# A change to a kernel

A Trainium2 kernel in raw Bass. Each change is traced through the code before it is run; then its result is given, and at the end why.

## The inputs

From the reference program:

~~~python
D_MODEL = 1024
BATCH = 1
SEQ = 512
DEPTH = 2
CTX_LEN = 256
GRID_W = 64
N_EVEN = (DEPTH + 1) // 2
N_ODD = DEPTH // 2
N_MOD = 9
D_FF = 2816
NORM_EPS = 1e-6
NEG_INF = -1e30
ROPE_BASE = 10000.0
NA_HEADS = 8
NA_HD = 64
NA_WIN_H = 8
NA_WIN_W = 16
NA_QB_W = 16
NA_KB_W = NA_QB_W + NA_WIN_W
NA_PROJ = 3 * NA_HEADS * NA_HD
DN_HEADS = 4
DN_DK = 128
DN_DV = 128
DN_CONV = 5
DN_CHUNK = 64
DN_QKV = DN_HEADS * (2 * DN_DK + DN_DV)
DN_PROJ = DN_QKV + DN_HEADS * DN_DV + 4 * DN_HEADS
EVEN_PROJ = NA_PROJ + DN_PROJ
EVEN_MIX_W = NA_HEADS * NA_HD + DN_HEADS * DN_DV
SWA_HEADS = 16
SWA_KV_HEADS = 4
SWA_HD = 64
SWA_WINDOW = 128
SWA_BLOCK = 128
ODD_PROJ = (SWA_HEADS + 2 * SWA_KV_HEADS) * SWA_HD
ODD_MIX_W = SWA_HEADS * SWA_HD
kernel_name = "hybrid_na_deltanet_swa_prefix_dit"
_drawn_inputs = setup_inputs
def setup_inputs(seed: int = 0) -> dict:
    key = jax.random.key(seed)
    ks = jax.random.split(key, 20)
    f32 = jnp.float32
    def nrm(k, shape, fan_in, gain=1.0):
        return jax.random.normal(k, shape, f32) * (gain * fan_in ** -0.5)
    dt = jnp.exp(jax.random.uniform(ks[14], (N_EVEN, 2, DN_HEADS), f32, math.log(1e-3), math.log(1e-1)))
    return {
        "x": jax.random.normal(ks[0], (BATCH, SEQ, D_MODEL), f32),
        "c": jax.random.normal(ks[1], (BATCH, D_MODEL), f32),
        "ctx": jax.random.normal(ks[2], (BATCH, CTX_LEN, D_MODEL), f32),
        "c_ctx": jax.random.normal(ks[3], (D_MODEL,), f32),
        "ada_w": nrm(ks[4], (DEPTH, D_MODEL, N_MOD * D_MODEL), D_MODEL, 0.5),
        "ada_b": 0.02 * jax.random.normal(ks[5], (DEPTH, N_MOD * D_MODEL), f32),
        "norm_g": 1.0 + 0.02 * jax.random.normal(ks[6], (DEPTH, 3, D_MODEL), f32),
        "ffn_w_up": nrm(ks[7], (DEPTH, 2, D_MODEL, 2 * D_FF), D_MODEL),
        "ffn_w_down": nrm(ks[8], (DEPTH, 2, D_FF, D_MODEL), D_FF),
        "even_w_in": nrm(ks[9], (N_EVEN, D_MODEL, EVEN_PROJ), D_MODEL),
        "even_w_out": nrm(ks[10], (N_EVEN, EVEN_MIX_W, D_MODEL), EVEN_MIX_W),
        "na_rpb": 0.1 * jax.random.normal(ks[11], (N_EVEN, NA_HEADS, 2 * NA_WIN_H - 1, 2 * NA_WIN_W - 1), f32),
        "dn_conv_w": nrm(ks[12], (N_EVEN, DN_CONV, DN_QKV), DN_CONV),
        "dn_a_log": jnp.log(jax.random.uniform(ks[13], (N_EVEN, 2, DN_HEADS), f32, 1.0, 16.0)),
        "dn_dt_bias": dt + jnp.log(-jnp.expm1(-dt)),
        "dn_norm_w": 1.0 + 0.02 * jax.random.normal(ks[15], (N_EVEN, DN_DV), f32),
        "odd_w_in": nrm(ks[16], (N_ODD, D_MODEL, ODD_PROJ), D_MODEL),
        "odd_w_out": nrm(ks[17], (N_ODD, ODD_MIX_W, D_MODEL), ODD_MIX_W),
        "swa_sink": jax.random.normal(ks[18], (N_ODD, SWA_HEADS), f32),
        "final_norm_g": 1.0 + 0.02 * jax.random.normal(ks[19], (D_MODEL,), f32),
    }
def setup_inputs(seed=0):
    import zlib
    import numpy as np
    out = dict(_drawn_inputs(seed))
    spreads = {}
    factors = {'norm_g': 7.243,
     'na_rpb': 23.609,
     'dn_norm_w': 8.0,
     'swa_sink': 8.0,
     'final_norm_g': 8.127}
    for name, (base, spread) in spreads.items():
        noise = np.random.default_rng([zlib.crc32(name.encode()), seed]).standard_normal(out[name].shape)
        drawn = base * np.exp(spread * noise) if base else spread * noise
        out[name] = __import__('jax').numpy.asarray(drawn.astype(out[name].dtype))
    for name, factor in factors.items():
        out[name] = (out[name] * factor).astype(out[name].dtype)
    return out
~~~

## The kernel

This version passes the check below. Parts that the changes do not touch are left out, as marked.

~~~python
import numpy as np
import concourse.bass as bass
from concourse import mybir
from contextlib import ExitStack
D = 1024
T_LAT, T_CTX = 512, 256
T = T_LAT + T_CTX
P = 128
KD = D // P
DEPTH = 2
N_MOD = 9
D_FF = 2816
# ... lines 13 to 16 left out
NA_HEADS, DN_HEADS, SWA_HEADS, SWA_KV = 8, 4, 16, 4
HD = 64
GRID_W, ROWS = 64, T_LAT // 64
NA_PROJ = 3 * NA_HEADS * HD
# ... lines 21 to 28 left out
NEG = -1e30
# ... lines 30 to 38 left out
def ffn_products(layer, f):
    items = []
    j = 0
    for part, n in enumerate(PARTS):
# ... lines 43 to 47 left out
def insert_before(items, match, extra):
    at = next(i for i, x in enumerate(items) if x[:len(match)] == match)
# ... lines 50 to 52 left out
def ada_plan(items):
    plan = {}
    def over(chosen, chunks):
        for c, chunk in enumerate(chunks):
            plan.setdefault(chosen[len(chosen) * c // len(chunks)], []).append(chunk)
    at = [i for i, x in enumerate(items) if x[0] in ("gate", "up", "down") and x[1:3] == (0, 0)][FUSED:]
    n = next(k for k, i in enumerate(at) if items[i][0] == "down")
    over(at[:n], ada_chunks(0, [2]))
    over(at[n:-2], ada_chunks(0, range(3, N_MOD)))
    over([i for i, x in enumerate(items) if x[0] in ("gate", "up", "down") and x[1:3] == (0, 1)][:-2],
# ... lines 63 to 70 left out
    if mixers:
        s += odd_products()
    s += late(5, ffn_products(1, 1)) + [("norm", 6)]
    return s
SCAN = [[4, 5, 0, 1, 2, 3], [5, 4, 3, 2, 1, 0]]
STEPS = T // P
LEVELS = 7
# ... lines 78 to 84 stand in the diff
        late = units[k - PT_LAG:k - PT_LAG + 1] if k >= PT_LAG else []
        items += [("PT", u) for u in late]
        items += [("S", u) for u in units[k:k + 1]]
        items += [("O", u) for u in late]
    return items
def group_of(u):
    return u // 4 if u < 24 else 6 + (u - 24) // 2
def first_of_group(u):
    return u % (4 if u < 24 else 2) == 0
def last_of_group(u):
    return u % (4 if u < 24 else 2) == (3 if u < 24 else 1)
def even_products():
    s = [("proj", 0, w, i) for w in ("dq", "dk", "dv") for i in range(4)] + [("proj", 0, "ab", 0)]
    s = s[:1] + [("norm", 1)] + s[1:]
    s += [("proj", 0, "z", 0), ("abt",)] + [("proj", 0, "z", i) for i in range(1, 4)]
# ... lines 100 to 123 stand in the diff
    s = []
    order = [("proj", 1, w, i) for w, n in (("k", 2), ("q", 8)) for i in range(n)]
    for i, x in enumerate(order):
        s.append(x)
        if i == 0:
            s.append(("norm", 4))
        else:
            s.append(("rope", i - 1))
        if i == 1:
            s += [("proj", 1, "v", 0), ("proj", 1, "v", 1)]
# ... lines 134 to 137 left out
def weight_slots(items):
    out = []
    for x in items:
        if x[0] in ("gate", "up", "out", "proj"):
            out.append((x, KD, 16 if x[2] == "ab" else P))
        elif x[0] == "down":
            out.append((x, PARTS[x[3]], P))
    return out
def build(nc, a, out, items):
# ... lines 147 to 149 left out
    slot_of = {x: n for n, (x, _, _) in enumerate(slots)}
    slot_at = np.concatenate([[0], np.cumsum([P * k * w for _, k, w in slots])]).tolist()
    number = {x: i for i, x in enumerate(items)}
    plan = ada_plan(items)
    ada_order = ada_chunks(0, [0]) + [c for i in sorted(plan) for c in plan[i]]
    ada_no = {c: n for n, c in enumerate(ada_order)}
    term_no = {c[:2]: n for n, c in enumerate([c for c in ada_order[ADA_FIRST:] if c[2] == KD - 1])}
    on_dve = lambda n: 2 * n
    norm_no = {x: i for i, x in enumerate([x for x in items if x[0] == "norm"])}
    glu_no = {x[1:]: i for i, x in enumerate([x for x in items if x[0] == "up"])}
    no = {kind: {x: i for i, x in enumerate([x for x in items if x[0] == kind])} for kind in {x[0] for x in items}}
    conv_no = {x: i for i, x in enumerate([x for x in items if x[0] == "proj" and x[2] in ("dq", "dk", "dv")])}
    stage_no = {x: i for i, x in enumerate([x for x in items if x[0] == "proj" and x[2] in ("z", "nq", "nk", "nv")])}
    odd_no = {x: i for i, x in enumerate([x for x in items if x[0] == "proj" and x[1] == 1])}
    pt_act_no = {x: i + 1 for i, x in enumerate([x for x in items if x[0] == "PT" and not 16 <= x[1] < 24])}
    proj_order = [x for x in items if x[0] == "proj" and x[1] == 0]
    res_no = {x: i for i, x in enumerate([x for x in items if x[0] in RESIDUAL])}
# ... lines 167 to 184 left out
    with ExitStack() as ctx:
        def sb(name, shape, dt=f32):
            return ctx.enter_context(nc.sbuf_tensor(name, shape, dt))
        def sem(name):
            return ctx.enter_context(nc.semaphore(name))
# ... lines 190 to 200 left out
        ident = sb("ident", [P, P])
        eps = sb("eps", [P, 1])
        rows = sb("rows", [P, 40])
# ... lines 204 to 233 left out
        o_acc = db("o_acc", [P, STEPS, 4 * P])
        masks = db("masks", [P, 4 + 2 * LEVELS, P])
        cacc = [db(f"cacc{i}", [P, T]) for i in range(2)]
        n_small = STEPS * 8
        ab, decay, beta, gc, eg, nbe, kdec, egl = (db(n, [P, STEPS, 16 if n == "ab" else 8])
                                               for n in ("ab", "g", "beta", "gc", "eg", "nbe", "kdec", "egl"))
        sp_a, sp_e, ea = db("sp_a", [P, STEPS, 8]), db("sp_e", [P, STEPS, 8]), db("ea", [P, 8])
# ... lines 241 to 244 left out
        nv = vb("nv", [P, 4, T])
# ... lines 246 to 254 left out
        sw_k, sw_vt = ob("sw_k", [P, 2, T]), ob("sw_vt", [P, STEPS, 2 * P])
# ... lines 256 to 266 left out
        dE, dEM, dEQ, dA, dAT, dQS = ([wb(f"{n}{i}", [P, 4, P]) for i in range(4)] for n in ("dE", "dEM", "dEQ", "dA", "dAT", "dQS"))
        guard.close()
        dX, dY, dN, dQK = dEM, dE, dA, dEQ
        dVb, dKd, dVn = dX, dN, dAT
        dS = [cacc[d][:, 0:4 * P].rearrange("p (h e) -> p h e", e=P) for d in range(2)]
        zt = [t[:, 0:4 * P] for t in (std, sumsq, sq[0], sq[1])]
        o_square = [rstd[:, 1 + P * hd:1 + P * hd + P] for hd in range(4)]
        l2_flat = o_acc[:, :, :].rearrange("p t c -> p (t c)")
        l2_sq = [l2_flat[:, T * i:T * i + T] for i in range(2)]
        l2_root, l2_inverse = l2_flat[:, 2 * T:3 * T], l2_flat[:, 3 * T:4 * T]
        m8 = ada_w[2][:, 0:6 * P].rearrange("p (b r c k) -> p b r c k", b=3, r=ROWS, c=4)
        bias_raw = [ada_w[i][:, 0:4 * P].rearrange("p (a r c k) -> p a r c k", a=2, r=ROWS, c=4) for i in range(2)]
        bias_out = [ada_w[i][:, 4 * P:8 * P] for i in range(2)]
# ... lines 280 to 285 stand in the diff
        bias_hbm = nc.dram_tensor("bias_hbm", (3, NA_HEADS, ROWS, 16, ROWS, 32), f32, kind="Internal").ap()
        psum = ctx.enter_context(nc.psum_tensor("psum", [P, 4096], f32))
        x_loaded, c_loaded, const_loaded = [sem(f"x_loaded{i}") for i in range(KD)], sem("c_loaded"), sem("const_loaded")
        c_cols_loaded, terms_loaded = sem("c_cols_loaded"), sem("terms_loaded")
        scale_loaded = [sem(f"scale_loaded{i}") for i in range(KD)]
        c_cols_ready, scale_one_set, start_gain, start_shift = (sem(n) for n in
            "c_cols_ready scale_one_set start_gain start_shift".split())
        start_product_done = sem("start_product_done")
        raw_loaded = [sem(f"raw_loaded{i}") for i in range(RAW_SLOTS)]
        start_loaded = [sem(f"start_loaded{i}") for i in range(ADA_FIRST)]
        ada_loaded = [sem(f"ada_loaded{i}") for i in range(ADA_BUFS)]
        ada_summed = sem("ada_summed")
        ada_biased = sem("ada_biased")
        hi_split, lo_split = sem("hi_split"), sem("lo_split")
        product_done = sem("product_done")
        sc_ready, eps_set = sem("sc_ready"), sem("eps_set")
        mod_ready = sem("mod_ready")
        squared, sq_summed, std_ready, rstd_ready = sem("squared"), sem("sq_summed"), sem("std_ready"), sem("rstd_ready")
        silu_done, glu_done, a_hi, a_lo = sem("silu_done"), sem("glu_done"), sem("a_hi"), sem("a_lo")
        h_updated = sem("h_updated")
        late_hi, late_lo, shift_hi, shift_lo = sem("late_hi"), sem("late_lo"), sem("shift_hi"), sem("shift_lo")
        ones_set, scaled, conv_biased, ab_biased = sem("ones_set"), sem("scaled"), sem("conv_biased"), sem("ab_biased")
        (conv_centre, conv_tap, convolved, staged, l2_squared, l2_std, l2_inv, l2_done, ab_read, gate_chain, gates_ready,
         cum_read, cum_scaled) = (sem(n) for n in
            "conv_centre conv_tap convolved staged l2_squared l2_std l2_inv l2_done ab_read gate_chain gates_ready cum_read cum_scaled".split())
        (dif_done, decay_ready, em_ready, eq_ready, lmat_done, a_ready, at_ready, qk_ready, x1_ready, y1_ready, n_ready, y_ready,
         x_ready, vb_ready, kd_ready, r_ready, qs_ready, vn_ready, s_ready, o_part, o_ready) = (sem("dn_" + n) for n in
            "dif_done decay_ready em_ready eq_ready lmat_done a_ready at_ready qk_ready x1_ready y1_ready n_ready y_ready x_ready vb_ready kd_ready r_ready qs_ready vn_ready s_ready o_part o_ready".split())
# ... lines 314 to 319 stand in the diff
        rpb_loaded, rpb_scaled, rpb_stored, bias_masked, bias_zeroed = (sem(n) for n in
            "rpb_loaded rpb_scaled rpb_stored bias_masked bias_zeroed".split())
        raw_bias_loaded = [sem(f"raw_bias_loaded{i}") for i in range(2)]
        bias_stored = [sem(f"bias_stored{i}") for i in range(2)]
        sink_scaled, sink_set, wmask_loaded = sem("sink_scaled"), sem("sink_set"), sem("wmask_loaded")
        (max_done, neg_max, exp_done, p0_normed, p1_normed, pt_act, pt_dve, inv_done, y_hi, y_lo, v_read, odd_read, rope_mul,
         rope_done) = (sem("at_" + n) for n in
            "max_done neg_max exp_done p0_normed p1_normed pt_act pt_dve inv_done y_hi y_lo v_read odd_read rope_mul rope_done".split())
        abs_done = sem("dn_abs_done")
        spilled_by = [sem(f"spilled_by{i}") for i in range(2)]
        out_ready, out_stored = sem("out_ready"), [sem(f"out_stored{i}") for i in range(2)]
        def work(x):
            return 2 * (x[1] % 2) + x[2]
        def group(x):
            return 2 * x[1] + x[2]
        def released(x):
            kind = x[0]
            n = no[kind][x] + 1
            if x in scaled_no:
                return [(scaled, scaled_no[x] + 1)]
            if kind == "start":
                return [(start_gain, KD)]
            if kind in RESIDUAL:
                return [(h_updated, res_no[x] + 1)]
            if kind == "dnV" and x[1] == LAST:
                return [(vb_ready, n)]
            if kind == "dnK":
                return [(r_ready, group(x) - 1), (qs_ready, group(x) - 1)]
            if kind == "S":
                return [(max_done, 2 * x[1] + 2)]
            if kind == "O":
                return [(y_lo, group_of(x[1]) + 1)]
            if kind == "PT":
# ... lines 353 to 358 stand in the diff
                      "cum": cum_read, "dnA": lmat_done, "dnN": n_ready, "dnY": y_ready, "dnX": x_ready, "dnV": kd_ready,
                      "dnU": vn_ready, "dnO": o_ready, "dny": dny_read, "vt": v_read, "rope": rope_done, "abt": ab_read}[kind], n)]
        place, turn = {}, 0
# ... lines 362 to 368 stand in the diff
                place[x] = (4 + 2 * x[2], 1 if kind == "dnU" or x[:2] == ("dnO", LAST) else 2)
            elif kind == "dny":
                place[x] = (5 + 2 * (DNY.index(x[1]) % 2), 1)
            elif x[:2] == ("vt", 0):
                place[x] = (2 - 2 * (x[2] % 2), 2)
            elif kind == "S":
                place[x] = (0, 4) if x[1] >= 24 else (2 * (x[1] % 2), 2)
            elif kind == "PT":
                place[x] = (4, 3 if x[1] >= 24 else 2 if x[1] < 16 else 1)
            elif kind == "O":
                place[x] = (7 if x[1] >= 24 else 6 + group_of(x[1]) % 2, 1)
            elif kind in ("vt", "start"):
                place[x] = (6 if kind == "start" else 4, 2)
            else:
                place[x] = (2 * (turn % 4), 2)
                turn += x != ("norm", 0)
        tenants, before = {}, {}
        for x in items:
            banks = range(place[x][0], sum(place[x]))
            before[x] = list(dict.fromkeys(tenants[b] for b in banks if b in tenants))
            if x[0] == "O":
                mine = [y for y in before[x] if y[0] == "O" and (y[1] < 24) == (x[1] < 24)]
                if mine:
                    before[x] = [("O", 4 * group_of(x[1]) - 5)] if x[1] < 24 else [("O", 24 + 2 * (group_of(x[1]) - 6) - 3)]
                    before[x] = [y for y in before[x] if first_of_group(x[1]) and y in number and (y[1] < 24) == (x[1] < 24)]
                x = next(("O", u) for u in range(x[1], 56) if last_of_group(u))
            tenants.update({b: x for b in banks})
        def banks_of(x):
            return psum[:, 512 * place[x][0]:512 * sum(place[x])]
        def start_bank(k):
            return banks_of(("start",))[:, 512 * (k % 2):512 * (k % 2) + 2]
        def segs_of(x):
# ... lines 401 to 404 left out
            return [LAT] if x[:2] == ("out", 1) or x[:3] == ("proj", 1, "q") else [LAT, CTX]
        def x_before(*match):
            at = next(i for i, x in enumerate(items) if x[:len(match)] == match)
# ... lines 408 to 469 left out
        def scores(x, a_):
            pair = banks_of(x)
# ... lines 472 to 502 left out
        def per_head(t, tile, d):
            return t[:, tile, 4 * d:4 * d + 4].unsqueeze(2).to_broadcast([P, 4, P])
# ... lines 505 to 523 left out
        U, STRICT, LEVEL = [0, 1], [2, 3], [4, 4 + LEVELS]
        def pair4(pair, half):
            return pair[:, 512 * half:512 * half + 512].rearrange("p (h s) -> p h s", s=P)
        block = ctx.enter_context(nc.Block())
        @block.sync
        def _(sp):
# ... lines 530 to 547 left out
            for dst, src in ((mean_w, "mean_w"), (ones_w, "ones_w"), (ident, "ident"), (dn_w, "dn_w")):
                sp.dma_start(dst[:, :], a[src]).then_inc(const_loaded, 16)
            sp.dma_start(rows[:, :], a["rows"].to_broadcast([P, 40])).then_inc(const_loaded, 16)
# ... lines 551 to 563 left out
                o, i = divmod(n, 4)
                sp.dma_start(ada_w[n % 2][:, 0:4 * P].rearrange("p (a k) -> p a k", a=2),
                             bias_hbm[o, 2 * i:2 * i + 2].rearrange("h r c a k -> (r c) h (a k)")).then_inc(raw_bias_loaded[n % 2], 16)
            def store_bias(n):
                o, i = divmod(n, 4)
                sp.wait_ge(bias_masked, n + 1)
                sp.dma_start(bias_final[o, i], bias_out[n % 2]).then_inc(bias_stored[n % 2], 16)
# ... lines 571 to 576 stand in the diff
                for w in range(2):
                    sp.dma_start(nqk[:, w, :, cols], scratch[4 + 4 * w:8 + 4 * w, :, cols].rearrange("k p t -> p k t")) \
                        .then_inc(nqk_loaded, 16)
            asked = [ADA_FIRST]
            def load_ada(last):
                upto = ADA_FIRST + sum(len(plan[i]) for i in plan if i <= last)
                for n in range(asked[0], upto):
# ... lines 584 to 586 left out
            for x in items:
                load_ada(number[x] if x[0] == "norm" and norm_no[x] else number[x] - ADA_LAG)
                if x in slot_of:
                    load_raw(slot_of[x] + (RAW_LEAD if x[0] == "proj" and x[1] == 0 else 0))
                if x[0] in ("gate", "up") and x[1:3] == (0, 0) and "dnA" in no:
# ... lines 592 to 597 left out
                    elif windows and x[5] >= 10:
                        if x[5] == 10 and x[0] == "gate":
                            sp.wait_ge(table_made, 16 * 16)
                        for wnd in windows[:8]:
                            window(*wnd)
                        windows = windows[8:]
# ... lines 604 to 609 stand in the diff
                    for q in range(len(zt)):
                        load_z(q)
                if x == ("dnO", LAST - 1, 1):
                    sp.wait_ge(product_done, number[("dnK", LAST - 1, 1)] + 1)
                    for cols in (slice(P, 3 * P), slice(4 * P, 6 * P)):
                        load_nv(cols)
                        load_nqk(cols)
                if x == ("dnV", LAST, 1):
                    sp.wait_ge(product_done, number[x] + 1)
                    for cols in (slice(0, P), slice(3 * P, 4 * P)):
                        load_nv(cols)
                if x == ("dnK", LAST, 1):
                    sp.wait_ge(product_done, number[x] + 1)
                    for cols in (slice(0, P), slice(3 * P, 4 * P)):
                        load_nqk(cols)
                    for q in range(len(zt), STEPS):
                        sp.wait_ge(dny_read, q - len(zt) + 1)
                        load_z(q)
                if x[0] == "proj" and x[1] == 0:
                    k = proj_order.index(x) - 12
                    if k == 0:
                        sp.wait_ge(bias_made, 16 * 3 * ROWS * NA_HEADS)
                        sp.wait_ge(ada_summed, on_dve(ADA_FIRST + sum(len(c) for i, c in plan.items() if i < number[x])))
# ... lines 633 to 646 left out
                if x == ("proj", 1, "k", 0):
                    sp.wait_ge(h_updated, res_no[x_before("proj", 1)] + 1)
# ... lines 649 to 659 left out
        def _(pool):
# ... lines 661 to 664 left out
            def split_up_to(n_slots):
                while done[0] < min(n_slots, len(slots)):
# ... lines 667 to 670 left out
                    nc.gpsimd.tensor_tensor(wl[n % SPLIT_SLOTS][:, 0:k * w], raw[n % RAW_SLOTS][:, 0:k * w],
                                            wh[n % SPLIT_SLOTS][:, 0:k * w].bitcast(f32), ALU.subtract).then_inc(lo_split, 1)
# ... lines 673 to 676 left out
            for x in items:
# ... lines 678 to 682 left out
                if x[0] == "dnA":
# ... lines 684 to 687 left out
                    nc.gpsimd.tensor_tensor(dEM[b][:, :, :], dE[b][:, :, :], over_heads(STRICT[d]), ALU.mult).then_inc(em_ready, 1)
                    nc.gpsimd.tensor_tensor(dEQ[b][:, :, :], dE[b][:, :, :], over_heads(U[d]), ALU.mult).then_inc(eq_ready, 1)
# ... lines 690 to 715 left out
                if x[0] == "S":
                    u = x[1]
                    if u >= 24:
# ... lines 719 to 725 left out
                        nc.gpsimd.tensor_copy(prob_o[u % PROBS][:, :, 0:1], sink8[:, 2 * t:2 * t + 2].unsqueeze(2)).then_inc(sink_set, 1)
# ... lines 727 to 731 left out
        def _(act):
            done = [0]
            def split_up_to(n_slots):
                while done[0] < min(n_slots, len(slots)):
# ... lines 736 to 738 left out
                    if n >= SPLIT_SLOTS:
                        act.wait_ge(product_done, number[slots[n - SPLIT_SLOTS][0]] + 1)
# ... lines 741 to 762 left out
            def y_high(x):
                u = x[1]
                act.wait_ge(product_done, number[x] + 1)
# ... lines 766 to 789 left out
            def conv_silu(c):
                if 0 <= c < 12:
                    act.wait_ge(conv_tap, 4 * c + 4)
                    nc.scalar.activation(dqkv[:, c // 4, c % 4, :], cacc[c % 2][:, :], ACT.Silu).then_inc(convolved, 1)
# ... lines 794 to 865 left out
            def gates():
# ... lines 867 to 872 left out
                nc.scalar.activation(ea[:, :], rows[:, 0:8], ACT.Exp).then_inc(gate_chain, 1)
                nc.scalar.activation(beta[:, :, :], ab[:, :, 8:16], ACT.Sigmoid).then_inc(gate_chain, 1)
            act.dma_start(c_cols[:, :, :], a["c_cols"]).then_inc(c_cols_loaded, 16)
            act.dma_start(cb[:, :, :].rearrange("p v k -> p (v k)"), a["cs"].to_broadcast([P, 2 * D])).then_inc(c_loaded, 16)
# ... lines 877 to 891 left out
            for x in items:
# ... lines 893 to 910 left out
                elif x[0] == "l2":
# ... lines 912 to 915 left out
                    nc.scalar.activation(l2_root, banks_of(x)[:, 0:T], ACT.Sqrt, bias=eps[:, :]).then_inc(l2_std, 1)
                elif x[0] == "cum":
# ... lines 918 to 921 left out
                    act.wait_ge(cum_scaled, 2)
                    nc.scalar.activation(kdec[:, :, :], kdec[:, :, :], ACT.Exp).then_inc(cum_scaled, 1)
                elif x[0] == "dnA":
                    d, n, b = x[2], group(x), work(x)
                    act.wait_ge(dif_done, n + 1)
                    nc.scalar.activation(dE[b][:, :, :], dE[b][:, :, :], ACT.Abs).then_inc(abs_done, 1)
                    act.wait_ge(abs_done, n + 1)
                    nc.scalar.activation(dE[b][:, :, :], dE[b][:, :, :], ACT.Exp, scale=-1.0).then_inc(decay_ready, 1)
                elif x[0] == "dnT":
                    act.wait_ge(product_done, i + 1)
                    nc.scalar.activation(dAT[work(x)][:, :, :], pair4(banks_of(x), 0), ACT.Copy).then_inc(at_ready, 1)
                elif x[0] == "dnY":
                    act.wait_ge(product_done, i + 1)
                    nc.scalar.activation(dY[work(x)][:, :, :], pair4(banks_of(x), 0), ACT.Copy).then_inc(y_ready, 1)
# ... lines 936 to 942 left out
                elif x[0] == "dnU":
                    act.wait_ge(product_done, i + 1)
                    nc.scalar.activation(dVn[work(x)][:, :, :], pair4(banks_of(x), 0), ACT.Copy).then_inc(vn_ready, 1)
                elif x[0] == "vt":
                    act.wait_ge(product_done, i + 1)
                    if x[1] == 0:
                        g = x[2]
                        act.wait_ge(o_ready, 2 * STEPS)
                        tiles = slice(2 * g, min(2 * g + 2, V_TILES))
                        w = 512 * (tiles.stop - tiles.start)
                        nc.scalar.activation(v_tile[:, tiles, :].rearrange("p c f -> p (c f)"), banks_of(x)[:, 0:w], ACT.Copy).then_inc(v_read, 1)
                    else:
                        nc.scalar.activation(sw_vt[:, 3 * x[2]:3 * x[2] + 3, :].rearrange("p c f -> p (c f)"),
                                             banks_of(x)[:, 0:6 * P], ACT.Copy).then_inc(v_read, 1)
# ... lines 957 to 982 left out
                if x[0] in ("proj", "l2") and l2_after(x) is not None:
                    j = l2_after(x)
                    act.wait_ge(convolved, 12)
                    if j >= 2:
                        act.wait_ge(product_done, number[l2_items[j - 2]] + 1)
                    nc.scalar.activation(l2_sq[j % 2], dqkv[:, j // 4, j % 4, :], ACT.Square).then_inc(l2_squared, 1)
                if x == ("dnY", LAST, 1, LEVELS - 1):
                    act.wait_ge(o_ready, 2 * LAST)
                    o_roots(0, DNY_EARLY)
                if x == ("dnO", LAST, 1):
                    act.wait_ge(o_ready, 2 * STEPS)
                    o_roots(DNY_EARLY, STEPS)
                if x in dny_split_at:
                    j = dny_split_at[x]
                    act.wait_ge(product_done, number[("dnO", LAST, 1)] + 1)
# ... lines 998 to 1006 left out
        def _(dve):
# ... lines 1008 to 1035 left out
            def scale_product(x):
                dve.wait_ge(product_done, number[x] + 1)
                if x[0] == "up" and glu_no[x[1:]] >= 2:
                    dve.wait_ge(a_lo, glu_no[x[1:]] - 1)
                if x[0] == "proj" and late_proj[x[1]].index(x) >= 2:
# ... lines 1041 to 1043 left out
                    elif y[2] == "ab":
                        dve.wait_ge(product_done, number[("abt",)] + 1)
# ... lines 1046 to 1076 left out
            def conv_taps(c):
# ... lines 1078 to 1080 left out
                for n, j in enumerate((0, 1, 3, 4)):
# ... lines 1082 to 1084 left out
                    for (lo, hi), t, _ in pieces(proj_order[c]):
                        first, last = lo - min(sh, 0), hi - max(sh, 0)
# ... lines 1087 to 1098 left out
            def split_low(n):
                _, k, w = slots[n]
                dve.wait_ge(hi_split, n + 1)
                nc.vector.tensor_tensor(wl[n % SPLIT_SLOTS][:, 0:k * w], raw[n % RAW_SLOTS][:, 0:k * w],
                                        wh[n % SPLIT_SLOTS][:, 0:k * w].bitcast(f32), ALU.subtract).then_inc(lo_split, 1)
# ... lines 1104 to 1112 left out
            def o_norms(group, first, last):
                dve.wait_ge(o_std, group + 1)
                nc.vector.reciprocal(oss[:, first:last, :], oss[:, first:last, :]).then_inc(o_inv, 1)
                dve.wait_ge(o_inv, group + 1)
                for j in range(first, last):
                    oa = o_acc[:, DNY[j], :].rearrange("p (h e) -> p h e", e=P)
                    nc.vector.tensor_tensor(oa, oa, oss[:, j, :].unsqueeze(2).to_broadcast([P, 4, P]), ALU.mult).then_inc(o_normed, 1)
            def a_matrix(x):
                d, n, tile, b = x[2], group(x), SCAN[x[2]][x[1]], work(x)
                dve.wait_ge(em_ready, n + 1)
                for hd in range(4):
                    ins = nc.vector.scalar_tensor_tensor(out=dA[b][:, hd, :], in0=pair4(banks_of(x), 1)[:, hd, :],
                                                         scalar=beta[:, tile, 4 * d + hd:4 * d + hd + 1],
                                                         in1=dEM[b][:, hd, :], op0=ALU.mult, op1=ALU.mult)
                ins.then_inc(lmat_done, 1)
                dve.wait_ge(lmat_done, n + 1)
                nc.vector.tensor_tensor(dA[b][:, :, :], dA[b][:, :, :], ident[:, :].unsqueeze(1).to_broadcast([P, 4, P]),
                                        ALU.add).then_inc(a_ready, 1)
# ... lines 1131 to 1182 left out
            for x in items:
                i = number[x]
# ... lines 1185 to 1202 left out
                elif x in scaled_no:
                    if x not in put_off:
                        finish_product(x)
                    if x == ("proj", 0, "nv", 1):
                        gates()
                elif x[0] == "abt":
                    dve.wait_ge(product_done, i + 1)
                    nc.vector.tensor_tensor(ab[:, :, :], banks_of(x)[:, 0:96].rearrange("p (t c) -> p t c", c=16),
                                            rows[:, 8:24].unsqueeze(1).to_broadcast([P, STEPS, 16]), ALU.add).then_inc(ab_read, 1)
# ... lines 1212 to 1220 left out
                                                   op0=ALU.mult, op1=ALU.mult).then_inc(l2_done, 1)
                elif x[0] == "cum":
                    dve.wait_ge(cum_read, 1)
                    cols = lambda b: banks_of(x)[:, b:b + 48].rearrange("p (t c) -> p t c", c=8)
                    nc.vector.tensor_copy(gc[:, :, :], cols(0)).then_inc(cum_scaled, 1)
                    dve.wait_ge(cum_scaled, 1)
# ... lines 1227 to 1240 stand in the diff
                    dve.wait_ge(eq_ready, n + 1)
                    nc.vector.tensor_tensor(dQK[b][:, :, :], pair4(banks_of(x), 1), dEQ[b][:, :, :], ALU.mult).then_inc(qk_ready, 1)
                elif x[0] == "dnN":
                    d, k, b = x[2], x[3], work(x)
                    dve.wait_ge(product_done, i + 1)
                    nc.vector.tensor_tensor(dN[b][:, :, :], pair4(banks_of(x), 0), over_heads(LEVEL[d] + k), ALU.mult).then_inc(n_ready, 1)
                elif x[0] == "dnX":
                    dve.wait_ge(product_done, i + 1)
                    nc.vector.tensor_copy(dX[work(x)][:, :, :], pair4(banks_of(x), 0)).then_inc(x_ready, 1)
                elif x[0] == "dnV":
                    d, tile, b = x[2], SCAN[x[2]][x[1]], work(x)
                    dve.wait_ge(product_done, i + 1)
                    nc.vector.tensor_tensor(dVb[b][:, :, :], pair4(banks_of(x), 0), per_head(beta, tile, d), ALU.mult).then_inc(vb_ready, 1)
                    if x[1] < LAST:
                        dve.wait_ge(cum_scaled, 3)
                        nc.vector.tensor_tensor(dKd[b][:, :, :], pair4(banks_of(x), 1), per_head(kdec, tile, d),
                                                ALU.mult).then_inc(kd_ready, 1)
                elif x[0] == "dnK":
                    d, tile, n, b = x[2], SCAN[x[2]][x[1]], group(x), work(x)
# ... lines 1260 to 1262 left out
                    for hd in range(4):
                        ins = nc.vector.scalar_tensor_tensor(out=dVb[b][:, hd, :], in0=pair4(banks_of(x), 0)[:, hd, :],
# ... lines 1265 to 1267 left out
                elif x[0] == "dnO":
                    d, st, tile, n, b = x[2], x[1], SCAN[x[2]][x[1]], group(x), work(x)
                    oa = o_acc[:, tile, :].rearrange("p (h e) -> p h e", e=P)
                    pair = banks_of(x)
                    first = SCAN[1 - d].index(tile) > st or (SCAN[1 - d].index(tile) == st and d == 0)
                    dve.wait_ge(product_done, i + 1)
                    if st == 0:
                        dve.wait_ge(spilled_by[d], 16 * 8)
                        nc.vector.tensor_copy(dS[d][:, :, :], pair4(pair, 1)).then_inc(s_ready, 1)
                        nc.vector.tensor_copy(oa, pair4(pair, 0)).then_inc(o_ready, 1)
                        continue
                    if st < LAST:
                        dve.wait_ge(s_ready, n)
                        for hd in range(4):
                            s_h = dS[d][:, hd, :]
                            ins = nc.vector.scalar_tensor_tensor(out=s_h, in0=s_h, scalar=egl[:, tile, 4 * d + hd:4 * d + hd + 1],
                                                                 in1=pair4(pair, 1)[:, hd, :], op0=ALU.mult, op1=ALU.add)
                        ins.then_inc(s_ready, 1)
                    dve.wait_ge(qs_ready, n - 1)
                    if first:
                        nc.vector.tensor_tensor(oa, pair4(pair, 0), dQS[b][:, :, :], ALU.add).then_inc(o_ready, 1)
                    else:
                        dve.wait_ge(o_ready, n)
                        nc.vector.tensor_tensor(oa, oa, dQS[b][:, :, :], ALU.add).then_inc(o_part, 1)
                        dve.wait_ge(o_part, o_part_no[x] + 1)
                        nc.vector.tensor_tensor(oa, pair4(pair, 0), oa, ALU.add).then_inc(o_ready, 1)
# ... lines 1294 to 1300 left out
                elif x[0] == "rope":
# ... lines 1302 to 1307 left out
                    nc.vector.tensor_tensor(dst, banks_of(x)[:, 0:T_LAT], rope_s[:, :], ALU.mult).then_inc(rope_mul, 1)
# ... lines 1309 to 1311 left out
                elif x[0] == "S":
# ... lines 1313 to 1320 left out
                    if u == 24:
                        dve.wait_ge(wmask_loaded, 48)
                        nc.vector.tensor_scalar(sink8[:, :], rows[:, 24:40], float(HD) ** 0.5, None, ALU.mult).then_inc(sink_scaled, 1)
# ... lines 1324 to 1331 left out
                elif x[0] == "PT":
# ... lines 1333 to 1335 left out
                    nc.vector.tensor_copy(probT(u)[:, 0:n, :], banks_of(x)[:, 0:n * P].rearrange("p (c q) -> p c q", q=P)) \
# ... lines 1337 to 1339 left out
                elif x[0] == "O" and last_of_group(x[1]):
# ... lines 1341 to 1344 left out
                    for k in range(dst.shape[1]):
                        ins = nc.vector.tensor_tensor(dst[:, k], src[:, k], hi[:, k].bitcast(f32), ALU.subtract)
                    ins.then_inc(y_lo, 1)
                elif x[0] in RESIDUAL:
# ... lines 1349 to 1353 left out
                    for v, (lo, hi) in enumerate(segs_of(x)):
                        ins = nc.vector.scalar_tensor_tensor(out=h[:, k, lo:hi], in0=banks_of(x)[:, lo:hi],
                                                             scalar=mod[:, x[1], gate_term(x), k, v:v + 1],
                                                             in1=h[:, k, lo:hi], op0=ALU.mult, op1=ALU.add)
                    ins.then_inc(h_updated, 1)
                    if x in squares:
                        m, q = squares[x]
                        if q:
                            add_square(m, q - 1)
                        if norm_items[m][1] in late_no:
# ... lines 1364 to 1371 stand in the diff
                    o_norms(1, DNY_EARLY, STEPS)
                if x in dny_split_at:
                    j = dny_split_at[x]
                    dve.wait_ge(dny_hi, j + 1)
                    nc.vector.tensor_tensor(ul[:, 4:8, u_tile(DNY[j])], y_tile(DNY[j]), uh[:, 4:8, u_tile(DNY[j])].bitcast(f32),
                                            ALU.subtract).then_inc(dny_lo, 1)
# ... lines 1378 to 1382 left out
        def _(pe):
            def dense_step(x, k, xh, xl):
                n, pair = slot_of[x], banks_of(x)
                K, w = slots[n][1:]
                for wt, xt, first, last in ((wh, xh, k == 0, False), (wh, xl, False, False), (wl, xh, False, k == K - 1)):
                    for lo, hi, cols in moving(x):
                        ins = nc.tensor.matmul(pair[0:w, lo:hi], wt[n % SPLIT_SLOTS][:, k * w:(k + 1) * w],
                                               xt[:, k, cols], start=first, stop=last)
# ... lines 1391 to 1412 left out
            for x in items:
                i = number[x]
                pair = banks_of(x)
# ... lines 1416 to 1436 left out
                elif x[0] == "norm":
# ... lines 1438 to 1440 left out
                    for lo, hi in segs_of(x):
                        ins = nc.tensor.matmul(pair[:, lo:hi], mean_w[:, :], sumsq[:, lo:hi], start=True, stop=True)
                    ins.then_inc(product_done, 1)
                elif x[0] == "abt":
                    pe.wait_ge(ab_biased, 1)
                    t_ab = out_tile(("proj", 0, "ab", 0))
                    for t in range(STEPS):
                        ins = nc.tensor.transpose(pair[:, 16 * t:16 * t + 16], t_ab[0:16, u_cols(P * t, P * t + P)], ident[0:16, 0:16])
                    ins.then_inc(product_done, 1)
                elif x in slot_of:
                    m = u_source(x)
                    ready = None
                    if x[0] in ("gate", "up", "proj") and fresh_norm[0] != m:
# ... lines 1454 to 1456 left out
                    if x[0] == "down" and x[4] == 0:
                        first = glu_no[next(y for y in items if y[0] == "up" and y[1:4] == x[1:4])[1:]]
                        ready = lambda k: pe.wait_ge(a_lo, first + k + 1)
                    if x[0] == "out" and x[2] == 0:
                        pe.wait_ge(y_lo, 6 if x[1] == 0 else 22)
                        pe.wait_ge(dny_lo, STEPS)
                    src = a_of(x) if x[0] == "down" else u_of(x)
                    dense(x, *src, ready=ready).then_inc(product_done, 1)
                elif x[0] == "l2":
                    j = no["l2"][x]
                    pe.wait_ge(l2_squared, j + 1)
                    for lo, hi in (LAT, CTX):
                        ins = nc.tensor.matmul(pair[:, lo:hi], ones_w[:, :], l2_sq[j % 2][:, lo:hi], start=True, stop=True)
                    ins.then_inc(product_done, 1)
                elif x[0] == "cum":
                    pe.wait_ge(gates_ready, 1)
                    pe.wait_ge(masks_loaded, 16)
                    cols = lambda b: pair[:, b:b + 48].rearrange("p (t c) -> p t c", c=8)
                    for d in range(2):
                        nc.tensor.matmul(cols(0)[:, :, 4 * d:4 * d + 4], masks[:, U[d], :], decay[:, :, 4 * d:4 * d + 4],
# ... lines 1477 to 1489 stand in the diff
                    for hd in range(4):
                        ins = nc.tensor.matmul(pair4(pair, 1)[:, hd, :], kT[:, hd, :], kT[:, hd, :], start=True, stop=True)
                    ins.then_inc(product_done, 1)
                elif x[0] == "dnT":
                    d, tile, b = x[2], SCAN[x[2]][x[1]], work(x)
                    for hd in range(4):
                        nc.tensor.matmul(pair4(pair, 1)[:, hd, :], dqkv[:, 1, hd, P * tile:P * tile + P],
                                         dqkv[:, 0, hd, P * tile:P * tile + P], start=True, stop=True)
                    pe.wait_ge(a_ready, group(x) + 1)
                    for hd in range(4):
                        ins = nc.tensor.transpose(pair4(pair, 0)[:, hd, :], dA[b][:, hd, :], ident[:, :])
                    ins.then_inc(product_done, 1)
                elif x[0] == "dnN":
                    d, k, n, b = x[2], x[3], group(x), work(x)
# ... lines 1504 to 1506 left out
                    else:
                        pe.wait_ge(x_ready, no["dnX"][("dnX", x[1], d, k - 1)] + 1)
                    for hd in range(4):
                        ins = nc.tensor.matmul(pair4(pair, 0)[:, hd, :], dAT[b][:, hd, :], dX[b][:, hd, :], start=True, stop=True)
                    ins.then_inc(product_done, 1)
                elif x[0] == "dnY":
                    d, k, n, b = x[2], x[3], group(x), work(x)
                    pe.wait_ge(n_ready, no["dnN"][("dnN",) + x[1:]] + 1)
                    if k == 1:
                        pe.wait_ge(y1_ready, n + 1)
                    for hd in range(4):
                        ins = nc.tensor.matmul(pair4(pair, 0)[:, hd, :], dN[b][:, hd, :], dY[b][:, hd, :], start=True, stop=True)
                    ins.then_inc(product_done, 1)
                elif x[0] == "dnX":
                    b = work(x)
                    pe.wait_ge(y_ready, no["dnY"][("dnY",) + x[1:]] + 1)
                    for hd in range(4):
                        ins = nc.tensor.transpose(pair4(pair, 0)[:, hd, :], dY[b][:, hd, :], ident[:, :])
                    ins.then_inc(product_done, 1)
                elif x[0] == "dnV":
                    tile = SCAN[x[2]][x[1]]
                    for w, half in ((2, 0), (1, 1))[:1 if x[1] == LAST else 2]:
                        for hd in range(4):
                            ins = nc.tensor.transpose(pair4(pair, half)[:, hd, :], dqkv[:, w, hd, P * tile:P * tile + P], ident[:, :])
                    ins.then_inc(product_done, 1)
                elif x[0] == "dnK":
                    d, tile, n, b = x[2], SCAN[x[2]][x[1]], group(x), work(x)
# ... lines 1534 to 1539 left out
                elif x[0] == "dnU":
# ... lines 1541 to 1544 left out
                    pe.wait_ge(y_ready, no["dnY"][("dnY", x[1], d, LEVELS - 1)] + 1)
# ... lines 1546 to 1565 left out
                elif x[0] == "vt":
                    if x[1] == 0:
                        pe.wait_ge(nv_loaded, 16 * 4)
                        for m in range(2 * x[2], min(2 * x[2] + 2, V_TILES)):
                            first = 64 * m if m < 7 else T_LAT + P * (m - 7)
# ... lines 1571 to 1573 left out
                    else:
                        pe.wait_ge(odd_read, odd_no[("proj", 1, "v", 1)] + 1)
# ... lines 1576 to 1633 left out
def mixer_weight(x, inputs):
    if x[0] == "proj" and x[1] == 0:
        w, i = inputs["even_w_in"][0], x[3]
        first = {"nq": 0, "nk": 512, "nv": 1024, "dq": NA_PROJ, "dk": NA_PROJ + 512, "dv": NA_PROJ + 1024,
                 "z": NA_PROJ + DN_QKV, "ab": NA_PROJ + DN_QKV + DN_HEADS * P}[x[2]]
        return w[:, first + P * i:first + (16 if x[2] == "ab" else P * i + P)]
    if x[0] == "proj":
# ... lines 1641 to 1643 left out
        first = SWA_HEADS * HD + (0 if x[2] == "k" else SWA_KV * HD)
# ... lines 1645 to 1650 left out
def constants():
# ... lines 1652 to 1657 left out
    for jb in (0, 1, 3):
# ... lines 1659 to 1662 left out
        m8.append(np.tile(np.where(ok, 0.0, NEG * HD ** 0.5), (ROWS, ROWS)))
# ... lines 1664 to 1711 left out
~~~

## The check

Each version is built for the chip and then run in the instruction-level simulator with its race detector on. The run must end, and the outputs must be finite and agree with the reference within bounds. A version can fail by a data race, a semaphore race, a deadlock, NaN or inf, wrong values, a read of memory that it has not written, or a refusal by the build. The simulator fills memory that was never written with NaN and refuses most reads of bytes that still belong to an earlier tile.

## Change 1, to the kernel above

~~~diff
--- before.py
+++ after.py
@@ -78,7 +78,6 @@
 LAST = STEPS - 1
 DNY = [4, 5, 1, 2, 0, 3]
 DNY_EARLY = 4
-LAST_STEP_AT, NEXT_STEP_AT = (1, 2, 3, 4), (6, 7, 11, 13)
 def attention_products(units):
     items = []
     for k in range(len(units) + PT_LAG):
@@ -100,24 +99,24 @@
     norms = [("l2", w, i) for w in ("dq", "dk") for i in range(4)]
     for i, x in enumerate([("proj", 0, w, i) for w in ("nq", "nk", "nv") for i in range(4)]):
         s += [x] + norms[i:i + 1] + ([("cum",)] if x == ("proj", 0, "nv", 2) else [])
+    s += [("rows",)]
     both = lambda kind, *r: [(kind, r[0], d, *r[1:]) for d in range(2)]
-    def step(st):
-        levels = [both("dnN", st, 1), both("dnY", st, 1), both("dnX", st, 1)]
-        for k in range(2, LEVELS):
-            levels += [both("dnN", st, k), both("dnY", st, k)] + ([both("dnX", st, k)] if k < LEVELS - 1 else [])
-        beside = {i: [] for i in range(len(levels))}
-        if st:
-            for i, x in zip(LAST_STEP_AT, both("dnU", st - 1) + both("dnO", st - 1)):
-                beside[i].append(x)
-        if st < LAST:
-            for i, x in zip(NEXT_STEP_AT, both("dnA", st + 1) + both("dnT", st + 1)):
-                beside[i].append(x)
-        return sum((g + beside[i] for i, g in enumerate(levels)), both("dnK", st - 1) if st > 1 else [])
-    s += both("dnA", 0) + both("dnT", 0)
-    for st in range(STEPS):
-        s += step(st) + both("dnV", st)
+    def step(st, scan):
+        gaps = [both("dnT", st)]
+        for k in range(1, LEVELS):
+            gaps += [both("dnN", st, k), both("dnY", st, k)] + ([both("dnX", st, k)] if k < LEVELS - 1 else [])
+        out = both("dnA", st) + scan[:2]
+        scan = scan[2:]
+        for i, g in enumerate(gaps):
+            out += g
+            out += scan[len(scan) * i // 9:len(scan) * (i + 1) // 9] if i < 9 else []
+        return out
+    s += step(0, [])
+    for st in range(LAST):
+        s += both("dnV", st)
+        s += step(st + 1, (both("dnK", st) if st else []) + both("dnU", st) + both("dnO", st))
     dny = [("dny", t) for t in DNY]
-    s += both("dnK", LAST) + both("dnU", LAST) + dny[0:2] + both("dnO", LAST) + dny[2:DNY_EARLY]
+    s += both("dnV", LAST) + both("dnK", LAST) + both("dnU", LAST) + dny[0:2] + both("dnO", LAST) + dny[2:DNY_EARLY]
     s += [("vt", 0, g) for g in range(5)] + dny[DNY_EARLY:] + attention_products(list(range(24)))
     return s + [("out", 0, i) for i in range(KD)]
 def odd_products():
@@ -280,6 +279,8 @@
         bias = [ada_w[i][:, :].rearrange("p (a k) -> p a k", a=2) for i in range(3)]
         wmask = [ada_w[i][:, 0:w] for i, w in enumerate((4 * P, 5 * P, 4 * P))]
         scratch = nc.dram_tensor("spill", (16, P, T), f32, kind="Internal").ap()
+        gc_rows = dQS[0][:, 0, :]
+        rows_hbm = nc.dram_tensor("rows_hbm", (STEPS * 8, P), f32, kind="Internal").ap()
         toeplitz = nc.dram_tensor("toeplitz", (16, NA_HEADS, 15, 48), f32, kind="Internal").ap()
         rpb8 = nc.dram_tensor("rpb8", (NA_HEADS, 15, 63), f32, kind="Internal").ap()
         bias_final = nc.dram_tensor("bias_final", (3, 4, P, 4 * P), f32, kind="Internal").ap()
@@ -314,6 +315,7 @@
         (o_summed, o_std, o_inv, o_normed, dny_read, dny_hi, dny_lo) = (sem("dn_" + n) for n in
             "o_summed o_std o_inv o_normed y_read y_hi y_lo".split())
         z_loaded = [sem(f"z_loaded{j}") for j in range(len(zt))]
+        rows_ready, rows_stored, rows_loaded = sem("rows_ready"), sem("rows_stored"), [sem(f"rows_loaded{d}") for d in range(2)]
         masks_loaded, table_made, bias_made, nv_loaded, nqk_loaded, m8_loaded, rope_loaded = (sem(n) for n in
             "masks_loaded table_made bias_made nv_loaded nqk_loaded m8_loaded rope_loaded".split())
         bias_loaded = [sem(f"bias_loaded{i}") for i in range(3)]
@@ -353,6 +355,8 @@
                 return [(pt_dve, n)] + ([(pt_act, pt_act_no[x])] if x in pt_act_no else [])
             if kind == "cum":
                 return [(cum_read, 2)]
+            if kind == "rows":
+                return [(rows_ready, 1)]
             if kind == "dnT":
                 return [(at_ready, n), (qk_ready, n)]
             return [({"norm": std_ready, "l2": l2_std,
@@ -362,7 +366,7 @@
         for x in items:
             kind = x[0]
             if kind in ("dnA", "dnT"):
-                place[x] = (4 + 2 * x[2], 2)
+                place[x] = (2 * x[2], 2)
             elif kind in ("dnN", "dnX", "dnY"):
                 place[x] = (2 * x[2] + (kind == "dnY"), 1)
             elif kind in ("dnV", "dnK", "dnU", "dnO"):
@@ -571,6 +575,10 @@
             def load_z(j):
                 sp.dma_start(zt[j % len(zt)].rearrange("p (k q) -> p k q", q=P),
                              scratch[0:4, :, P * DNY[j]:P * DNY[j] + P].rearrange("k p q -> p k q")).then_inc(z_loaded[j % len(zt)], 16)
+            def load_rows(st, d):
+                first = 8 * SCAN[d][st] + 4 * d
+                sp.dma_start(dE[2 * (st % 2) + d][:, :, :], rows_hbm[first:first + 4, :].unsqueeze(0).to_broadcast([P, 4, P])) \
+                    .then_inc(rows_loaded[d], 16)
             def load_nv(cols):
                 sp.dma_start(nv[:, :, cols], scratch[12:16, :, cols].rearrange("k p t -> p k t")).then_inc(nv_loaded, 16)
             def load_nqk(cols):
@@ -604,6 +612,17 @@
                 if x == ("proj", 0, "dq", 0):
                     sp.wait_ge(h_updated, KD * len(PARTS))
                     sp.dma_start(masks[:, :, :], a["masks"]).then_inc(masks_loaded, 16)
+                if x == ("rows",):
+                    sp.wait_ge(rows_ready, 1)
+                    sp.dma_start(rows_hbm, gc_rows[0:STEPS * 8, :]).then_inc(rows_stored, 16)
+                    sp.wait_ge(rows_stored, 16)
+                    sp.wait_ge(product_done, number[("proj", 0, "nv", 3)] + 1)
+                    for d in range(2):
+                        load_rows(1, d)
+                if x[0] == "dnU" and x[1] + 2 < STEPS:
+                    sp.wait_ge(product_done, number[x] + 1)
+                    sp.wait_ge(dif_done, group(x) + 3)
+                    load_rows(x[1] + 2, x[2])
                 if x == ("dnV", 0, 0):
                     for half in range(2):
                         sp.wait_ge(spilled_by[half], 16 * 8)
@@ -1227,14 +1246,19 @@
                     nc.vector.tensor_tensor(kdec[:, :, :], cols(48), gc[:, :, :], ALU.subtract).then_inc(cum_scaled, 1)
                     nc.vector.scalar_tensor_tensor(out=nbe[:, :, :], in0=beta[:, :, :], scalar=-1.0, in1=eg[:, :, :],
                                                    op0=ALU.mult, op1=ALU.mult).then_inc(cum_read, 1)
+                elif x[0] == "rows":
+                    dve.wait_ge(product_done, i + 1)
+                    nc.vector.tensor_copy(gc_rows[0:STEPS * 8, :], banks_of(x)[0:STEPS * 8, 0:P]).then_inc(rows_ready, 1)
                 elif x[0] == "dnA":
                     d, n, tile, b = x[2], group(x), SCAN[x[2]][x[1]], work(x)
                     dve.wait_ge(product_done, i + 1)
-                    nc.vector.tensor_tensor(dE[b][:, :, :], pair4(banks_of(x), 0), per_head(gc, tile, d),
-                                            ALU.subtract).then_inc(dif_done, 1)
-                    if n == 1:
+                    if x[1]:
+                        dve.wait_ge(rows_loaded[d], 16 * x[1])
+                    nc.vector.tensor_tensor(dE[b][:, :, :], dE[b][:, :, :] if x[1] else pair4(banks_of(x), 0),
+                                            per_head(gc, tile, d), ALU.subtract).then_inc(dif_done, 1)
+                    if d == 1:
                         for y in range(2):
-                            a_matrix(("dnA", 0, y))
+                            a_matrix(("dnA", x[1], y))
                 elif x[0] == "dnT":
                     d, n, b = x[2], group(x), work(x)
                     dve.wait_ge(product_done, i + 1)
@@ -1364,8 +1388,6 @@
                             late_low(norm_items[m], q)
                         if q == KD - 1:
                             add_square(m, q)
-                if x[0] == "dnX" and x[2] == 1 and x[1] < LAST and x[3] in (3, 4):
-                    a_matrix(("dnA", x[1] + 1, x[3] - 3))
                 if x == ("dnK", LAST, 1):
                     o_norms(0, 0, DNY_EARLY)
                 if x == ("dnO", LAST, 1):
@@ -1477,13 +1499,17 @@
                                          start=True, stop=True)
                     nc.tensor.matmul(pair[:, 48:96], ones_w[:, :], decay[:, :, :].rearrange("p t c -> p (t c)"),
                                      start=True, stop=True).then_inc(product_done, 1)
+                elif x[0] == "rows":
+                    pe.wait_ge(cum_scaled, 1)
+                    nc.tensor.transpose(pair[0:STEPS * 8, 0:P], gc[:, :, :].rearrange("p t c -> p (t c)"), ident[:, :]) \
+                        .then_inc(product_done, 1)
                 elif x[0] == "dnA":
                     d, tile, b = x[2], SCAN[x[2]][x[1]], work(x)
                     if x[1] == 0:
                         pe.wait_ge(l2_done, 8)
                         pe.wait_ge(cum_read, 2)
                     kT = dqkv[:, 1, :, P * tile:P * tile + P]
-                    for hd in range(4):
+                    for hd in range(0 if x[1] else 4):
                         c = 4 * d + hd
                         nc.tensor.matmul(pair4(pair, 0)[:, hd, :], decay[:, tile, c:c + 1].to_broadcast([P, P]), masks[:, U[d], :],
                                          start=True, stop=True)
~~~

### Trace

1. Hunks in order.
 - Constants: `LAST_STEP_AT, NEXT_STEP_AT` removed.
 - `even_products`: new item `("rows",)`. `dnA(st+1)`/`dnT(st+1)` move out of step st to the head of step st+1. `dnK`, `dnU`, `dnO` of st are interleaved there.
 - Buffers: `gc_rows = dQS[0][:, 0, :]` and DRAM `rows_hbm` (48, 128).
 - Semaphores `rows_ready`, `rows_stored`, `rows_loaded[0..1]`.
 - `released`: `rows` gives `(rows_ready, 1)`.
 - `place`: `dnA`, `dnT` go from banks 4+2d to banks 2d, 2d+1.
 - SP: `load_rows`, the store and first loads at `rows`, and later loads at `dnU`.
 - DVE: a copy at `rows`; `dnA` with st>0 subtracts in place from the DMA-loaded dE; `a_matrix` runs at d==1 of every step; the old call at `dnX` goes.
 - PE: a transpose at `rows`; `dnA` with st>0 skips the four gc broadcast matmuls.

2. Item order. `gaps` holds 1 + 5·3 + 2 = 18 groups. For st+1=1, scan is dnU(0,·), dnO(0,·): dnU goes straight after dnA(1), and the other two come out where 2(i+1)//9 steps, at i=4 and i=8. For st+1=3, scan has six: `scan[:2]` is dnK(2,·), and the remaining four come out at i=2, 4, 6, 8 as dnU0, dnU1, dnO0, dnO1. For st+1=5 the same, and dnV, dnK, dnU, dnO of LAST follow. No item is lost or doubled, and dnK(0) is absent as before. Each dnK(st) follows dnO(st-1), whose DVE part updates dS. Sound.

3. Value of the rows. Formerly half 0 was decay against `masks[:, U[d], :]`, which is gc[s] in every partition. `gc` is [P, 6, 8]; flattened it has 48 columns, and its transpose has row 8·tile+c. `first = 8 * SCAN[d][st] + 4 * d` takes rows for c = 4d..4d+3. For st=1, d=1: tile 4, first = 36, rows 36..39, heads 0..3 of direction 1. Broadcast to [P, 4, P] this matches dE. Last load: st=5, d=0, tile 3, rows 24..27; in bounds. Values close.

4. `rows` on PE: `pe.wait_ge(cum_scaled, 1)`. Could another increment meet it? The first is the `tensor_copy(gc)`, after which DVE waits for 1 itself; ACT adds only after `cum_scaled` 2. So 1 means gc is written. The output pair[0:48, 0:128] is one bank, fp32, like the `abt` transpose. The bank comes from the `turn` branch and enters `tenants`, and the release `(rows_ready, 1)` fires on the DVE copy that reads it. Later `turn` items shift by one pair, but `before` is computed from actual tenants. Closed.

5. Does anything unpack `("rows",)` wrongly? `("cum",)` and `("abt",)` already have length one, and the printed tests use slices or test x[0] first. `no` covers the kind. No failure in printed lines.

6. gc_rows memory. DVE writes dQS[0] after `product_done` of rows, hence after nv 3's products. The DMA stores after `rows_ready` 1; SP waits `rows_stored` 16, and only then reads DRAM, which the Trainium skill's DMA page requires for a DMA that reads what another wrote. The next user of dQS[0] is work 0 with st=2 (dnK(0) does not exist; dnK(1) uses 2 and 3). Before it, DVE passed `rows_loaded[0] >= 16`, which follows SP's wait on `rows_stored`. Which earlier buffers share this arena lies in left-out lines; the printed guard is the product wait.

7. First loads: `load_rows(1, d)` writes dE[2], dE[3], unused by step 0, whose works are 0 and 1. They are ordered after `rows_ready` and nv 3. DVE waits `16 * x[1]` = 16 for st=1. Does some leftover reader of the underlying arena remain? Not decidable from printed lines; the explicit nv 3 wait covers the PE readers.

8. Later loads. At dnU(0,0): waits product_done of dnU(0,0) and `dif_done >= 3`, then writes dE[0]. dE is also dY; the last PE reader of dY for step 0 is dnU(0,0). Earlier users are ACT's Abs/Exp and the final Y copies, with `y_ready` waited for by PE before dnU. The pool reads for dEM and dEQ come before: `em_ready` feeds a_matrix and then dnT; `eq_ready` feeds `qk_ready`, which releases the dnT bank that dnN needs. All precede dnU's product. Middle: dnU(2,1), group 5, waits dif_done 8, the eighth increment, dnA(3,1). Last: dnU(3,1), group 7, waits 10, dnA(4,1); loads st 5 into dE[2·1+1]=dE[3], the buffer of work(3,1). Right.

9. `rows_loaded[d]` values: 16·st for st 1..5, five loads. Could two loads in flight fill one count? Load st+2 is issued only after dif of (st+1, d), which itself followed the full 16·(st+1). One DMA at a time per semaphore, so full counts only. Closed.

10. Deadlock: SP at dnU(st) needs dif of dnA(st+1), which sits earlier in items on both PE and DVE and depends on load st+1, issued at dnU(st-1) or at `rows`. No cycle there. SP at `rows` waits on DVE passing nv 3; whether a spill needed for that is issued later on SP is in left-out lines. The printed dnV(0,0) wait for 16·8 spills per half only requires them issued before dnV.

11. DVE at dnA(st,1): dif for d=1, then a_matrix(0) waits `em_ready` 2st+1, then 2st+2. ACT needs dif_done of each, both already issued; pool follows decay_ready. The printed waits advance. `lmat_done` counts stay (st,0), (st,1), equal to `no["dnA"]+1`. PE's dnT waits a_ready and, through `before`, lmat_done; a_matrix precedes dnT and the interleaved dnK in DVE order. Closed.

12. PSUM banks. dnA(d) and dnT(d) hold 2d and 2d+1. dnT(d) waits for dnA(d)'s lmat_done, whose increment follows the DVE reads of half 1; at step 0 the half 0 read precedes it on DVE. dnN and dnY wait for at_ready and qk_ready. dnA(st+1) waits for the last dnN/dnX at 2d and dnY at 2d+1. Banks 4..7 hold dnV, dnK, dnU, dnO in sequence; dnU(0) follows dnV(0) with kd_ready, and the `dnK` release of group-1 is 1 for its first group 2. No collision found.

13. Aliases under the new order. dKd=dN=dA, dVb=dX=dEM, dVn=dAT, dQK=dEQ, each with four works. Step st+2 reuses step st's. dnO(st), the last reader, lies within step st+1, before dnA(st+2); DVE still waits `product_done` of dnA(st+2) before dif, and ACT and pool chain from dif. So skipping the half-0 matmuls drops no order.

14. End of scan: nv/nqk columns of tiles 1, 2, 4, 5 load after dnK(4,1)'s product; SCAN[·][5] uses tiles 3 and 0, so dnA(5), dnT(5) are untouched. dnV(LAST) and dnK(LAST) still guard tiles 0 and 3. ACT's `o_ready >= 10` at dnY(5,1,6) is met by dnO(4,1), now at gap 8. Closed.

15. Legality: SP copies fp32 to fp32 if dE and dQS are f32, as the use of dE (as dY) beside `ident` without bitcast suggests; the last dim is contiguous, and the zero stride is on the source. The DVE subtraction in place has identical input and output patterns.

16. Weighing. No certain fault is found. The riskiest access is the DMA into dE[work(st)] for st+2, closed by `sp.wait_ge(product_done, number[x] + 1)` with `dif_done >= group(x) + 3`. The remaining doubt is the arena beneath dQS[0] and dE[2..3], written earlier than before, and the SP wait at `rows`. The forecast is a pass.

Verdict before the run: it passes the check (chance of passing: 79 in 100).

### Result

The version passed the check.

## Why change 1 passed

A near version failed with a data race:

~~~text
RaceCondition: Single-core race (core 0)
WRITE(cacc0) without proper synchronization with prior op READ(cacc0) that updates spilled_by0 to 128, but this WRITE only waited on spilled_by0 >= 112. The prior op is SDMA packets on HWDGE queue of Activation (qActDynamicHW) engines 0,1,2,3,4,5,6,7,8,9,10,11,12,13,14,15 (#18 on engine 0).
Prior Instruction I-3539 : ACT DMACopy wait:S[staged]>=15 out=[dt.float32@spill_set+1376256:[[768, 128], [1, 768]]] in=[dt.float32@cacc0_set:[[768, 128], [1, 768]]] queue=qActDynamicHW mode=Copy oob_is_err=True cce_op=AluOpType.bypass single_packet=False ant_dge_precooked=True  update:S[spilled_by0]+=16
[cut]
~~~

From that version to this one:

~~~diff
--- before.py
+++ after.py
@@ -280,5 +280,5 @@
         wmask = [ada_w[i][:, 0:w] for i, w in enumerate((4 * P, 5 * P, 4 * P))]
         scratch = nc.dram_tensor("spill", (16, P, T), f32, kind="Internal").ap()
-        gc_rows = cacc[0][:, 4 * P:5 * P]
+        gc_rows = dQS[0][:, 0, :]
         rows_hbm = nc.dram_tensor("rows_hbm", (STEPS * 8, P), f32, kind="Internal").ap()
         toeplitz = nc.dram_tensor("toeplitz", (16, NA_HEADS, 15, 48), f32, kind="Internal").ap()
@@ -622,4 +622,5 @@
                 if x[0] == "dnU" and x[1] + 2 < STEPS:
                     sp.wait_ge(product_done, number[x] + 1)
+                    sp.wait_ge(dif_done, group(x) + 3)
                     load_rows(x[1] + 2, x[2])
                 if x == ("dnV", 0, 0):
~~~

The easiest place to break was the temporary for the transposed gate sums. The near version used `cacc[0][:, 4 * P:5 * P]`. The message names an Activation-queue DMA that waited `staged>=15` and reads cacc0 into the spill at offset 1376256 = 14 · 98304, slot 14, nv 2. It raises `spilled_by0` to 128, while the later write had waited only for 112. The message is cut before naming the writer; it is likely the DVE `tensor_copy` into `gc_rows`. Engine order does not wait for a DMA's read; a wait for its full semaphore count does (message and DMA page).

`gc_rows = dQS[0][:, 0, :]` is not a staging buffer. Its next user, the scan at group 4, comes after `rows_loaded[0]` reached 16, which SP issues only after `rows_stored` reached 16. In both versions dS, which also lies in cacc, is guarded by `dve.wait_ge(spilled_by[d], 16 * 8)`.

The second differing line, `sp.wait_ge(dif_done, group(x) + 3)`, holds load st+2 until DVE has passed its wait for 16·(st+1). Without it two DMAs could be in flight on one `rows_loaded[d]`, and the DMA page says their partial increments can fill one count. No run isolates that line (not run).

On a chip. No chip run of this version is shown, and a pass in the simulator leaves that open.

The trace in hindsight. Steps 6 and 9 decided it: the chain from `rows_stored` to the next user of dQS[0], and one row load in flight per semaphore.

Step 3 is false in "Last load: st=5, d=0, tile 3, rows 24..27". The last load is d=1: `SCAN[1][5]` is 0, so first = 4, rows 4..7. It is in bounds too, and step 8 names dnU(3,1) rightly.

Steps 6 and 7 rested on left-out arena lines, step 4 partly on left-out ACT lines, step 10 on left-out spill lines, and step 15 on guessed dtypes. The pass settles these doubts for the simulator's check. The trace never named the spill DMA's read as the hazard for a temporary placed there.

To carry over. When a change puts a new temporary in an existing buffer, list the DMAs that still read that buffer and check for a wait on their full count. When a DMA stream reuses one semaphore and its consumer waits for each DMA's count rather than for the total, check that the consumer or the issuing engine has passed a wait for the earlier count before the next DMA is issued.
